# MLA layer: the query-latent projections are interleaved with the start of the first head pair's projection, and the filler budgets of the attention loop are retuned

A Trainium2 kernel in Tile, reviewed for correctness before it was run.

## The reference

~~~python
import jax, jax.numpy as jnp
from jax import lax
import numpy as np
D_MODEL = 1024
BATCH = 1
SEQ = 512
DEPTH = 2
N_MIXERS = 2
N_POOL_LAYERS = (DEPTH + 1) // 2
N_MLA_LAYERS = DEPTH // 2
POOL_WINDOWS = (2, 4, 8, 16)
N_POOL_GROUPS = len(POOL_WINDOWS)
POOL_GROUP = D_MODEL // N_POOL_GROUPS
N_HEADS = D_MODEL // 128
QK_NOPE = 128
QK_ROPE = 64
QK_HEAD = QK_NOPE + QK_ROPE
V_HEAD = 128
Q_LORA = 3 * D_MODEL // 4
KV_LORA = D_MODEL // 4
ROPE_THETA = 10000.0
Q_BLOCK = 128
D_FF = 2816
FFN_HALF = 0.5
EPS = 1e-6
kernel_name = "hybrid_pool_mla_macaron_trunk"
def rmsnorm(x, gain):
    x32 = x.astype(jnp.float32)
    y = x32 * lax.rsqrt(jnp.mean(x32 * x32, axis=-1, keepdims=True) + EPS)
    return (y * gain.astype(jnp.float32)).astype(x.dtype)
def swiglu(h, w_gate, w_up, w_down):
    return (jax.nn.silu(h @ w_gate) * (h @ w_up)) @ w_down
def pool_mixer(h, w, scale):
    B, S, D = h.shape
    u = h.astype(jnp.float32).reshape(B, S, N_POOL_GROUPS, POOL_GROUP)
    cs = jnp.pad(jnp.cumsum(u, axis=1), ((0, 0), (1, 0), (0, 0), (0, 0)))
    sums = []
    for g, w_len in enumerate(POOL_WINDOWS):
        c = cs[:, :, g]
        lower = jnp.pad(c[:, :S + 1 - w_len], ((0, 0), (w_len - 1, 0), (0, 0)))
        sums.append(c[:, 1:] - lower)
    window_sum = jnp.stack(sums, axis=2)
    t = jnp.arange(S)
    count = jnp.minimum(t[:, None] + 1, jnp.array(POOL_WINDOWS, jnp.int32)[None, :])
    pooled = window_sum / count.astype(jnp.float32)[None, :, :, None] - u
    y = jnp.einsum('bsgc,gcd->bsgd', pooled.astype(h.dtype), w).reshape(B, S, D)
    return y * scale
def rope_tail(x, cos, sin):
    x_nope, x_pe = jnp.split(x, [QK_NOPE], axis=-1)
    x1, x2 = jnp.split(x_pe, 2, axis=-1)
    c = cos[:, :, None, :].astype(x.dtype)
    s = sin[:, :, None, :].astype(x.dtype)
    return jnp.concatenate([x_nope, x1 * c - x2 * s, x2 * c + x1 * s], axis=-1)
def causal_attention(q, k, v):
    B, S, H, Dq = q.shape
    nb = S // Q_BLOCK
    qb = q.reshape(B, nb, Q_BLOCK, H, Dq).transpose(1, 0, 3, 2, 4)
    kt = k.transpose(0, 2, 1, 3)
    vt = v.transpose(0, 2, 1, 3)
    kpos = jnp.arange(S)
    scale = QK_HEAD ** -0.5
    def one_block(args):
        q_blk, blk = args
        s = jnp.einsum('bhqd,bhkd->bhqk', q_blk, kt,
                       preferred_element_type=jnp.float32) * scale
        qpos = blk * Q_BLOCK + jnp.arange(Q_BLOCK)
        s = jnp.where(kpos[None, :] <= qpos[:, None], s, -jnp.inf)
        p = jax.nn.softmax(s, axis=-1).astype(vt.dtype)
        return jnp.einsum('bhqk,bhkv->bhqv', p, vt)
    out = lax.map(one_block, (qb, jnp.arange(nb)))
    return out.transpose(1, 0, 3, 2, 4).reshape(B, S, H, V_HEAD)
def mla_mixer(h, cos, sin, w_in, q_norm, w_q_up, kv_norm, w_kv_up,
              q_head_norm, k_head_norm, w_out):
    B, S, _ = h.shape
    lat = h @ w_in
    cq, ckv, k_pe = jnp.split(lat, [Q_LORA, Q_LORA + KV_LORA], axis=-1)
    q = (rmsnorm(cq, q_norm) @ w_q_up).reshape(B, S, N_HEADS, QK_HEAD)
    kv = (rmsnorm(ckv, kv_norm) @ w_kv_up).reshape(B, S, N_HEADS, QK_NOPE + V_HEAD)
    k_nope, v = jnp.split(kv, [QK_NOPE], axis=-1)
    k = jnp.concatenate(
        [k_nope, jnp.broadcast_to(k_pe[:, :, None, :], (B, S, N_HEADS, QK_ROPE))], axis=-1)
    q = rope_tail(rmsnorm(q, q_head_norm), cos, sin)
    k = rope_tail(rmsnorm(k, k_head_norm), cos, sin)
    o = causal_attention(q, k, v)
    return o.reshape(B, S, N_HEADS * V_HEAD) @ w_out
def setup_inputs(seed: int = 0) -> dict:
    key = jax.random.key(seed)
    ks = jax.random.split(key, 24)
    f32 = jnp.float32
    def dense(k, shape, fan_in):
        return jax.random.normal(k, shape, f32) * fan_in ** -0.5
    def gain(k, shape):
        return 1.0 + 0.05 * jax.random.normal(k, shape, f32)
    x = jax.random.normal(ks[0], (BATCH, SEQ, D_MODEL), f32)
    offsets = jax.random.randint(ks[1], (BATCH, 1), 0, 4096, dtype=jnp.int32)
    positions = (jnp.arange(SEQ, dtype=jnp.int32)[None, :] + offsets).astype(jnp.int32)
    return {
        "x": x,
        "positions": positions,
        "ffn1_norm": gain(ks[2], (DEPTH, D_MODEL)),
        "ffn1_w_gate": dense(ks[3], (DEPTH, D_MODEL, D_FF), D_MODEL),
        "ffn1_w_up": dense(ks[4], (DEPTH, D_MODEL, D_FF), D_MODEL),
        "ffn1_w_down": dense(ks[5], (DEPTH, D_FF, D_MODEL), D_FF),
        "mix_norm": gain(ks[6], (DEPTH, D_MODEL)),
        "pool_w": dense(ks[7], (N_POOL_LAYERS, N_POOL_GROUPS, POOL_GROUP, POOL_GROUP), POOL_GROUP),
        "pool_scale": gain(ks[8], (N_POOL_LAYERS, D_MODEL)),
        "mla_w_in": dense(ks[9], (N_MLA_LAYERS, D_MODEL, Q_LORA + KV_LORA + QK_ROPE), D_MODEL),
        "mla_q_norm": gain(ks[10], (N_MLA_LAYERS, Q_LORA)),
        "mla_w_q_up": dense(ks[11], (N_MLA_LAYERS, Q_LORA, N_HEADS * QK_HEAD), Q_LORA),
        "mla_kv_norm": gain(ks[12], (N_MLA_LAYERS, KV_LORA)),
        "mla_w_kv_up": dense(ks[13], (N_MLA_LAYERS, KV_LORA, N_HEADS * (QK_NOPE + V_HEAD)), KV_LORA),
        "mla_q_head_norm": gain(ks[14], (N_MLA_LAYERS, QK_HEAD)),
        "mla_k_head_norm": gain(ks[15], (N_MLA_LAYERS, QK_HEAD)),
        "mla_w_out": dense(ks[16], (N_MLA_LAYERS, N_HEADS * V_HEAD, D_MODEL), N_HEADS * V_HEAD),
        "ffn2_norm": gain(ks[17], (DEPTH, D_MODEL)),
        "ffn2_w_gate": dense(ks[18], (DEPTH, D_MODEL, D_FF), D_MODEL),
        "ffn2_w_up": dense(ks[19], (DEPTH, D_MODEL, D_FF), D_MODEL),
        "ffn2_w_down": dense(ks[20], (DEPTH, D_FF, D_MODEL), D_FF),
    }
def reference(x, positions, ffn1_norm, ffn1_w_gate, ffn1_w_up, ffn1_w_down, mix_norm,
              pool_w, pool_scale, mla_w_in, mla_q_norm, mla_w_q_up, mla_kv_norm,
              mla_w_kv_up, mla_q_head_norm, mla_k_head_norm, mla_w_out,
              ffn2_norm, ffn2_w_gate, ffn2_w_up, ffn2_w_down):
    inv_freq = 1.0 / (ROPE_THETA ** (jnp.arange(0, QK_ROPE, 2, dtype=jnp.float32) / QK_ROPE))
    ang = positions.astype(jnp.float32)[..., None] * inv_freq
    cos, sin = jnp.cos(ang), jnp.sin(ang)
    for i in range(DEPTH):
        h = rmsnorm(x, ffn1_norm[i])
        x = x + FFN_HALF * swiglu(h, ffn1_w_gate[i], ffn1_w_up[i], ffn1_w_down[i])
        h = rmsnorm(x, mix_norm[i])
        j = i // N_MIXERS
        if i % N_MIXERS == 0:
            x = x + pool_mixer(h, pool_w[j], pool_scale[j])
        else:
            x = x + mla_mixer(h, cos, sin, mla_w_in[j], mla_q_norm[j], mla_w_q_up[j],
                              mla_kv_norm[j], mla_w_kv_up[j], mla_q_head_norm[j],
                              mla_k_head_norm[j], mla_w_out[j])
        h = rmsnorm(x, ffn2_norm[i])
        x = x + FFN_HALF * swiglu(h, ffn2_w_gate[i], ffn2_w_up[i], ffn2_w_down[i])
    return x
_drawn_inputs = setup_inputs
def setup_inputs(seed=0):
    import zlib
    import numpy as np
    out = dict(_drawn_inputs(seed))
    spreads = {}
    factors = {'mla_q_norm': 8.0, 'mla_kv_norm': 7.697, 'mla_q_head_norm': 8.0, 'mla_k_head_norm': 8.0}
    for name, (base, spread) in spreads.items():
        noise = np.random.default_rng([zlib.crc32(name.encode()), seed]).standard_normal(out[name].shape)
        drawn = base * np.exp(spread * noise) if base else spread * noise
        out[name] = __import__('jax').numpy.asarray(drawn.astype(out[name].dtype))
    for name, factor in factors.items():
        out[name] = (out[name] * factor).astype(out[name].dtype)
    return out
~~~

## The kernel before

This version passed the check below.

Parts that the change does not touch are left out, as marked.

~~~python
from contextlib import ExitStack
import numpy as np
import concourse.bass as bass
import concourse.tile as tile
from concourse import mybir
from concourse._compat import with_exitstack
F32 = mybir.dt.float32
F32R = mybir.dt.float32r
I32 = mybir.dt.int32
AF = mybir.ActivationFunctionType
ALU = mybir.AluOpType
AX = mybir.AxisListType
PSUM = bass.MemoryType.PSUM
P = 128
D = 1024
S = 512
FF = 2816
KD = D // P
NT = S // P
NFT = FF // P
CHUNKS = ((0, 4), (4, 10), (10, 16), (16, 22))
WINDOWS = (2, 4, 8, 16)
H = 8
DN, DR = 128, 64
QL, KVL = 768, 256
KQ, KKV = QL // P, KVL // P
EPS = 1e-6
WC = 1024
BW = P + 16
NEG = -1.0e30
MAGIC = 12582912.0
TWO_PI = 2.0 * np.pi
G_FFN1, G_MIX, G_FFN2 = 0, 16, 32
G_PS, G_Q, G_KV, G_QN, G_KN = 48, 56, 62, 64, 65
NG = 66
INV_FREQ_BITS = np.array(
# ... lines 37 to 60 left out
def trunk(ctx: ExitStack, tc: tile.TileContext, a: dict, out: bass.AP):
    nc = tc.nc
    cp = ctx.enter_context(tc.tile_pool(name="cp", bufs=1))
    xp = ctx.enter_context(tc.tile_pool(name="xp", bufs=1))
    sp = ctx.enter_context(tc.tile_pool(name="sp", bufs=39))
    wp = ctx.enter_context(tc.tile_pool(name="wp", bufs=3))
    kp = ctx.enter_context(tc.tile_pool(name="kp", bufs=2))
    tp = ctx.enter_context(tc.tile_pool(name="tp", bufs=2))
    pa = ctx.enter_context(tc.tile_pool(name="pa", bufs=6, space=PSUM))
    pb = ctx.enter_context(tc.tile_pool(name="pb", bufs=2, space=PSUM))
    def acc():
        return pa.tile([P, S], F32, tag="acc", name="acc")
    def aux():
        return pb.tile([P, S], F32, tag="aux", name="aux")
    def slot(shape=None):
        return sp.tile(shape or [P, S], F32R, tag="slot", name="slot")
    def work(shape=None):
        return kp.tile(shape or [P, S], F32, tag="work", name="work", bufs=7)
    def small(n, dt=F32, tag=None, bufs=3):
        return tp.tile([P, n], dt, tag=tag or f"sm{n}", name="small", bufs=bufs)
    def mm(ps, lhsT, rhs, start, stop, skip=False):
        nc.tensor.matmul(ps, lhsT, rhs, start=start, stop=stop, skip_group_check=skip)
    def mm3(ps, w, x, first, last):
        mm(ps, w[0], x[0], first, False)
        mm(ps, w[0], x[1], False, False)
        mm(ps, w[1], x[0], False, last)
    def split(src, hi, lo, scale=None):
        if scale is None:
            nc.scalar.activation(hi, src, AF.Copy)
            nc.vector.tensor_tensor(out=lo, in0=src, in1=hi.bitcast(F32), op=ALU.subtract)
        else:
            nc.scalar.activation(hi, src, AF.Copy, scale=scale)
            nc.vector.scalar_tensor_tensor(
                out=lo, in0=src, scalar=scale, in1=hi.bitcast(F32), op0=ALU.mult, op1=ALU.subtract
            )
    def load_w(src, cols):
        raw = wp.tile([P, WC], F32, tag="raw", name="raw")
        hi = wp.tile([P, WC], F32R, tag="whi", name="whi")
        lo = wp.tile([P, WC], F32R, tag="wlo", name="wlo")
# ... lines 100 to 102 left out
    gains = cp.tile([P, NG], F32, name="gains")
    nc.scalar.dma_start(gains, a["gains"])
    xs = [xp.tile([P, S], F32, tag=f"x{j}", name=f"x{j}") for j in range(KD)]
    ident = cp.tile([P, P], F32, name="ident")
    ones = cp.tile([P, P], F32, name="ones")
    nc.vector.memset(ones, 1.0)
    nc.scalar.activation(small(1, tag="mx", bufs=6), ones[:, 0:1], AF.Copy)
    def rsqrt(v, n, out=None):
# ... lines 111 to 116 left out
        for last in (False, False, True):
# ... lines 118 to 121 left out
            )
            y2 = out if last and out is not None else small(n, tag=f"rsy{n}")
            nc.vector.scalar_tensor_tensor(
                out=y2, in0=t, scalar=1.5, in1=y, op0=ALU.add, op1=ALU.mult
# ... lines 126 to 128 left out
    class Prep:
# ... lines 130 to 136 left out
        def square(self, j):
            if self.sq is None:
                self.sq = kp.tile([P, S], F32, tag="sqacc", name="sqacc", bufs=1)
                nc.scalar.activation(self.sq, xs[j], AF.Square)
            else:
                q = work()
                nc.scalar.activation(q, xs[j], AF.Square)
                nc.vector.tensor_tensor(out=self.sq, in0=self.sq, in1=q, op=ALU.add)
        def add(self, j):
            if self.late:
                self.halve(j)
                self.todo.append(j)
                return
            steps = (self.square, self.halve) if j >= KD - 1 else (self.halve, self.square)
            for step in steps:
                step(j)
        def squares(self):
            while self.todo:
                self.square(self.todo.pop(0))
        def rstd(self):
# ... lines 157 to 161 left out
            return rsqrt(v, NT, tp.tile([P, NT], F32, tag="rstd", name="rstd", bufs=2))
        def rstd_rows(self, r):
            ps = aux()
            for i in range(NT):
                dg = tp.tile([P, P], F32, tag="diag", name="diag", bufs=2)
                nc.vector.tensor_scalar(dg, ident, r[:, i : i + 1], None, op0=ALU.mult)
                mm(ps[:, i * P : (i + 1) * P], ones, dg, True, True)
            rows = kp.tile([P, S], F32, tag="rows", name="rows", bufs=2)
            nc.scalar.activation(rows, ps, AF.Copy)
            return rows
    def opening(wg, wu, prep):
        half = WC // 2
        ws = []
        for _ in range(2):
            ws.append([
                wp.tile([P, WC], dt, tag=t, name=t)
# ... lines 178 to 209 left out
    def ffn(n, layer, prep, nxt, first=False, final=False):
        wg, wu, wd = (a[f"ffn{n}_{k}"] for k in ("gate", "up", "down"))
        with tc.tile_pool(name="fp", bufs=1) as fp:
            ffn_in(fp, wg[layer], wu[layer], wd[layer], prep, nxt, first, final)
    def ffn_in(fp, wg, wu, wd, prep, nxt, first, final):
        xh = prep.halves
        C = S // 2
        KH = KD // 2
# ... lines 218 to 230 left out
        def gated(zg, zu):
            z = zg[-1][1]
            for cs, g in zg:
                nc.scalar.activation(z[:, cs], g[:, cs] if g is z else g, AF.Silu)
            return halved(z, zu)
        def halved(z, zu):
# ... lines 237 to 241 left out
        def extra():
            return fp.tile([P, S], F32R, tag="t", name="t", bufs=6)
        def normed(k):
            tag, dt = (("s", F32), ("s", F32), ("chi", F32R), ("clo", F32R))[k]
            both = fp.tile([P, 2 * S], dt, tag=tag, name=tag, bufs=2)
            both = both.bitcast(F32) if dt is F32R else both
            kept.append(both)
            for e, j in enumerate((k, KH + k)):
# ... lines 250 to 253 left out
                )
                xn[j] = (extra(), extra()) if j == KD - 1 else (slot(), slot())
                split(t, *xn[j])
        def x_sums(k):
            b12, b11, b22, b21 = (kept[k][:, c * C : (c + 1) * C] for c in range(4))
            t = fp.tile([P, 4 * C], F32, tag="m", name="m", bufs=2)
# ... lines 260 to 262 left out
            for e in range(2):
                new = extra if k == 0 else slot
                hi, lo = new(), new()
                split(t[:, e * S : (e + 1) * S], hi, lo)
                ts[k, 2 * e] = hi[:, :C], lo[:, :C]
                ts[k, 2 * e + 1] = hi[:, C:], lo[:, C:]
        def w_sums(top, low):
            hw = WC // 2
            rt = wp.tile([P, WC], F32, tag="raw", name="raw")
            rl = wp.tile([P, WC], F32, tag="raw", name="raw")
# ... lines 273 to 275 left out
            s12 = fp.tile([P, WC], F32, tag="s", name="s", bufs=2)
            s34 = fp.tile([P, WC], F32, tag="s", name="s", bufs=2)
# ... lines 278 to 283 left out
            def halves(pool, src, n, tag, bufs=None):
                hi = pool.tile([P, n], F32R, tag=tag + "hi", name="hi", bufs=bufs)
                lo = pool.tile([P, n], F32R, tag=tag + "lo", name="lo", bufs=bufs)
# ... lines 287 to 293 left out
        class Two:
            def __init__(self, w, f, opens):
                self.w, self.opens = (w[f], w[f + 1]), opens
            def load(self):
                a11, a12, a22, s1, s2, s3, s4 = w_sums(*self.w)
                self.r, self.q = acc()[:, :C], acc()
                self.z = fp.tile([P, 2 * S], F32, tag="z", name="z", bufs=3)
                self.kept = fp.tile([P, 4 * C], F32, tag="m", name="m", bufs=2)
# ... lines 302 to 310 left out
            def product(self, n):
                block(*self.products[n])
                c = [slice(e * C, (e + 1) * C) for e in range(4)]
                if n in (1, 6, 7):
                    part = self.r if n != 7 else self.q[:, C:]
                    nc.scalar.activation(self.kept[:, c[(1, 6, 7).index(n)]], part, AF.Copy)
                elif n == 5:
# ... lines 318 to 324 left out
        def twos(todo):
            last = None
            for two in (*todo, None):
                if two:
                    two.load()
                if not last or not two:
                    one = last or two
                    for n in (5, 4, 3) if last else (1, 2, 7, 6):
                        one.product(n)
                else:
                    for one, n in (
                        (last, 5), (two, 1), (last, 4), (two, 7), (two, 6), (last, 3), (two, 2)
# ... lines 337 to 356 left out
        def summed(i):
            return lambda k: ts[k, i]
        def block(p, w, xk, first, last):
            for k in range(KH):
                ks = slice(k * P, (k + 1) * P)
                for e, (i, j) in enumerate(((0, 0), (0, 1), (1, 0))):
                    mm(
                        p, w[i][:, ks], xk(k)[j], first and k == 0 and e == 0,
                        last and k == KH - 1 and e == 2, skip=True,
                    )
        for f0, f1 in CHUNKS:
            hs = []
            for f in range(f0, min(f1, 4), 2):
                if first and f == 0:
                    pg, pu = opening(wg[0], wu[0], prep)
                else:
                    pg = product(wg[f], xh)
                    if f == 0:
# ... lines 375 to 396 left out
            if f0:
                z = None
                todo = [Two(w, f, f == f0 and w is wg) for f in range(f0, f1, 2) for w in (wg, wu)]
                for e, two in enumerate(twos(todo)):
                    if e % 2 == 0:
                        z = silu(two)
                    else:
                        times(z, two)
            nf = f1 - f0
            for m in range(KD):
                if f0 == 0 and m % 2 and m > 1:
                    x_sums(m // 2)
                hi, lo = load_w(wd[m][:, f0 * P : f1 * P], nf * P)
                nc_ = 2 if final and f1 == NFT and m == KD - 1 else 1
                for e in range(nc_):
                    p = acc()
# ... lines 413 to 425 left out
    def pool_layer(prep, nxt):
        with tc.tile_pool(name="pp", bufs=1) as pp:
            braw = pp.tile([P, 2, 4, BW], F32, name="braw")
            nc.scalar.dma_start(braw, a["band"])
            band = pp.tile([P, 2, 4, 3 * P], F32R, name="band")
            nc.gpsimd.memset(band.rearrange("p v g t -> p (v g t)").bitcast(F32), 0.0)
            nc.scalar.activation(band[:, :, :, P : P + BW], braw, AF.Copy)
            corr = pp.tile([P, 4, 16], F32, name="corr")
            nc.scalar.dma_start(corr, a["corr"])
            psc = pp.tile([P, KD], F32, name="psc")
# ... lines 436 to 461 left out
            def pools(q, m):
# ... lines 463 to 465 left out
                for i in range(NT):
                    at = min(i, 2) * P
                    b = P if i < NT - 1 else 0
                    for e in range(2):
                        mm(
# ... lines 471 to 501 left out
    def rope_tables():
        n = NT * 32
        with tc.tile_pool(name="rp", bufs=1) as rp:
            def tmp(name, dt=F32):
                return rp.tile([P, n], dt, name=name)
            pos_i = rp.tile([P, NT], I32, name="pos_i")
# ... lines 508 to 510 left out
            hg = rp.tile([P, 2, 64], F32, name="hg")
            nc.sync.dma_start(hg, a["rope_gains"])
            pos = rp.tile([P, NT], F32, name="pos")
# ... lines 514 to 542 left out
            fma(t, k, -c[0])
            for step in (1, 2):
                fma(t, k, -c[step])
                fma(t, m, d0[step])
                fma(t, m1, d1[step])
            k = rounded("k2", t, 1.0 / TWO_PI)
            for step in range(3):
                fma(t, k, -c[step])
            lim = 3.1415925
            nc.vector.tensor_scalar(t, t, lim, -lim, op0=ALU.min, op1=ALU.max)
# ... lines 553 to 562 left out
            for w, name in enumerate("qk"):
                t1 = cp.tile([P, NT, 64], F32, name=f"t1{name}")
                t2 = cp.tile([P, NT, 64], F32, name=f"t2{name}")
# ... lines 566 to 574 left out
    def mla_layer(prep, nxt):
        with tc.tile_pool(name="mp", bufs=1) as mp:
            mask = mp.tile([P, P], F32, name="mask")
            nc.scalar.dma_start(mask, a["mask"])
            gqk = mp.tile([P, 1], F32, name="gqk")
            nc.vector.tensor_mul(gqk, gains[:, G_QN : G_QN + 1], gains[:, G_KN : G_KN + 1])
            def keep(n, name):
                return mp.tile([P, n], F32, name=name)
            def turned(src):
                p = aux()
                for i in range(NT):
                    nc.tensor.transpose(p[:, i * P : (i + 1) * P], src(i), ident)
                return p
            xh = prep.halves
            lat, sums = {}, {}
            def latent(m):
                hi, lo = load_w(a["w_in"][m], WC)
                p = acc()
                for k in range(KD):
                    ks = slice(k * P, (k + 1) * P)
                    mm3(p, (hi[:, ks], lo[:, ks]), xh[k], k == 0, k == KD - 1)
                lat[m] = (slot(), slot())
                split(p, *lat[m], gains[:, G_Q + m : G_Q + m + 1])
                e = m // KQ
                if e not in sums:
                    sums[e] = kp.tile([P, S], F32, tag="rows", name="lsq", bufs=2)
                    nc.scalar.activation(sums[e], p, AF.Square)
                else:
                    q = work()
                    nc.scalar.activation(q, p, AF.Square)
                    nc.vector.tensor_add(sums[e], sums[e], q)
            latent(KQ)
            r = prep.rstd()
            latent(KQ + 1)
            raw = wp.tile([P, WC], F32, tag="raw", name="raw")
            both = wp.tile([P, WC], F32R, tag="whi", name="whi")
            nc.sync.dma_start(raw[:, : KD * DR], a["w_kpe"])
            wv = both.rearrange("p (k e f) -> p k e f", k=KD, e=2)
            split(
                raw[:, : KD * DR].rearrange("p (k f) -> p k f", k=KD), wv[:, :, 0], wv[:, :, 1]
            )
            pk = acc()
            for k in range(KD):
                for e in range(2):
                    mm(
                        pk, both[:, k * P : (k + 1) * P], xh[k][e],
                        k == 0 and e == 0, k == KD - 1 and e == 1,
                    )
            kfm = work()
            nc.scalar.activation(kfm, pk, AF.Copy)
            pv = turned(lambda i: kfm[:, i * P : (i + 1) * P]).rearrange(
                "p (i e f) -> p i e f", i=NT, e=2
            )
            kraw = work()[:, : NT * DR]
            kraw_v = kraw.rearrange("p (i f) -> p i f", i=NT)
            nc.scalar.activation(kraw_v, pv[:, :, 0], AF.Copy)
            nc.vector.tensor_tensor(out=kraw_v, in0=pv[:, :, 1], in1=kraw_v, op=ALU.add)
            def rotated(dst, src, tab, heads):
                t1, t2 = tab
                def b(t, lo, hi):
                    n = hi - lo
                    return t[:, :, lo:hi].unsqueeze(2).broadcast_to([P, NT, heads, n])
                tmp = work([P, NT, 2, 64])[:, :, :heads, :]
                nc.vector.tensor_tensor(
                    out=tmp[:, :, :, 0:32], in0=src[:, :, :, 32:64], in1=b(t2, 0, 32), op=ALU.mult
                )
                nc.vector.tensor_tensor(
                    out=tmp[:, :, :, 32:64], in0=src[:, :, :, 0:32], in1=b(t2, 32, 64), op=ALU.mult
                )
                nc.vector.tensor_tensor(out=dst, in0=src, in1=b(t1, 0, 64), op=ALU.mult)
                nc.vector.tensor_tensor(out=dst, in0=dst, in1=tmp, op=ALU.add)
            krot = mp.tile([P, NT, DR], F32, name="krot")
            rotated(krot.unsqueeze(2), kraw_v.unsqueeze(2), tabs["k"], 1)
            r2, skp = keep(NT, "r2"), keep(NT, "skp")
            nc.vector.tensor_mul(r2, r, r)
            ksq = work()[:, : NT * DR]
            nc.scalar.activation(ksq, kraw, AF.Square)
            nc.vector.tensor_reduce(
                out=skp, in_=ksq.rearrange("p (i f) -> p i f", i=NT), op=ALU.add, axis=AX.X
            )
            nc.vector.tensor_mul(skp, skp, r2)
            def latent_rms(e, n):
                ps = aux()
                for i in range(NT):
                    mm(ps[:, i : i + 1], sums[e][:, i * P : (i + 1) * P], ones[:, 0:1], True, True)
                v = small(NT, tag="ms")
                nc.vector.scalar_tensor_tensor(
                    out=v, in0=ps[:, :NT], scalar=1.0 / n, in1=r2, op0=ALU.mult, op1=ALU.mult
                )
                nc.vector.tensor_scalar(v, v, EPS, None, op0=ALU.add)
                f, f2 = keep(NT, f"f{e}"), keep(NT, f"ff{e}")
                nc.vector.tensor_mul(f, rsqrt(v, NT), r)
                nc.vector.tensor_mul(f2, f, f)
                return f, f2
            for m in range(KQ):
                latent(m)
            nc.scalar.activation(small(1, tag="mx", bufs=6), gqk, AF.Exp)
            be, be2 = latent_rms(1, KVL)
            al, al2 = latent_rms(0, QL)
            def bh(t):
                return t.unsqueeze(2).broadcast_to([P, NT, 2])
            def twice(t):
                return t.unsqueeze(1).broadcast_to([P, 2, DR])
            def rsqrt_of(ss, f2, more=None):
                v = tp.tile([P, NT, 2], F32, tag="v8", name="v8", bufs=2)
                nc.vector.tensor_tensor(out=v, in0=ss, in1=bh(f2), op=ALU.mult)
                if more is not None:
                    nc.vector.tensor_tensor(out=v, in0=v, in1=bh(more), op=ALU.add)
                vf = v.rearrange("p i h -> p (i h)")
                nc.vector.tensor_scalar(
                    vf, vf, 1.0 / (DN + DR), EPS, op0=ALU.mult, op1=ALU.add
                )
                return rsqrt(vf, 2 * NT).rearrange("p (i h) -> p i h", i=NT)
            def project(c, got):
                qsb = mp.tile([P, NT, 2, DN + DR], F32, tag="qsb", name="qsb", bufs=2)
                kn = mp.tile([P, NT, 2, DN], F32, tag="kn", name="kn", bufs=2)
                vhi = mp.tile([P, NT, 2, DN], F32R, tag="vhi", name="vhi", bufs=2)
                vlo = mp.tile([P, NT, 2, DN], F32R, tag="vlo", name="vlo", bufs=2)
                ss = tp.tile([P, 2, NT, 2], F32, tag="ss", name="ss", bufs=2)
                fq = tp.tile([P, NT, 2], F32, tag="fq", name="fq", bufs=2)
                kpe = mp.tile([P, NT, 2, 2, DR], F32, tag="kpe", name="kpe", bufs=2)
                got += [qsb, kn, kpe, vhi, vlo, fq]
                hi, lo = load_w(a["w_kv"][c], WC)
                for i in range(NT):
                    ts = slice(i * P, (i + 1) * P)
                    p = acc()
                    for k in range(KKV):
                        x = lat[KQ + k]
                        ws = slice(k * 512, (k + 1) * 512)
                        mm3(
                            p, (x[0][:, ts], x[1][:, ts]), (hi[:, ws], lo[:, ws]),
                            k == 0, k == KKV - 1,
                        )
                    pv = p.rearrange("p (h e d) -> p h e d", h=2, e=2)
                    nc.scalar.activation(kn[:, i], pv[:, :, 0, :], AF.Copy)
                    for h in range(2):
                        junk = work()
                        nc.scalar.activation(
                            junk[:, :DN], pv[:, h, 0, :], AF.Square,
                            accum_out=ss[:, 1, i, h : h + 1],
                        )
                    split(pv[:, :, 1, :], vhi[:, i], vlo[:, i], be[:, i : i + 1])
                    yield 6.0
                y = rsqrt_of(ss[:, 1], be2, skp)
                fkn = tp.tile([P, NT, 2], F32, tag="fkn", name="fkn", bufs=2)
                fkp = tp.tile([P, NT, 2], F32, tag="fkp", name="fkp", bufs=2)
                nc.vector.tensor_tensor(out=fkn, in0=y, in1=bh(be), op=ALU.mult)
                nc.vector.tensor_tensor(out=fkp, in0=y, in1=bh(r), op=ALU.mult)
                def scaled(h, i):
                    nc.gpsimd.tensor_scalar(
                        kn[:, i, h], kn[:, i, h], fkn[:, i, h : h + 1], 1.0,
                        op0=ALU.mult, op1=ALU.mult,
                    )
                    nc.gpsimd.tensor_scalar(
                        kpe[:, i, h], twice(krot[:, i]), fkp[:, i, h : h + 1], 1.0,
                        op0=ALU.mult, op1=ALU.mult,
                    )
                todo = [(h, i) for h in range(2) for i in range(NT)]
                ws3 = [load_w(a["w_q"][c, e], 2 * 384) for e in range(3)]
                for i in range(NT):
                    ts = slice(i * P, (i + 1) * P)
                    p = acc()
                    for k in range(KQ):
                        hi, lo = ws3[k // 2]
                        x = lat[k]
                        ws = slice(k % 2 * 384, (k % 2 + 1) * 384)
                        mm3(
                            p[:, :384], (x[0][:, ts], x[1][:, ts]), (hi[:, ws], lo[:, ws]),
                            k == 0, k == KQ - 1,
                        )
                        if k % 2 and k < KQ - 1:
                            if todo:
                                scaled(*todo.pop(0))
                            yield 4.5
                    nc.scalar.activation(
                        qsb[:, i].rearrange("p h d -> p (h d)"), p[:, :384], AF.Copy
                    )
                    for h in range(2):
                        junk = work()
                        nc.scalar.activation(
                            junk[:, :192], p[:, h * 192 : (h + 1) * 192], AF.Square,
                            accum_out=ss[:, 0, i, h : h + 1],
                        )
                    if i < NT - 1:
                        yield 4.5
                qpe = mp.tile([P, NT, 2, 2, DR], F32, tag="qpe", name="qpe")
                got.append(qpe)
                rotated(qpe[:, :, :, 0], qsb[:, :, :, DN:], tabs["q"], 2)
                nc.scalar.activation(qpe[:, :, :, 1], qpe[:, :, :, 0], AF.Copy)
                y = rsqrt_of(ss[:, 0], al2)
                nc.vector.tensor_tensor(out=fq, in0=y, in1=bh(al), op=ALU.mult)
                nc.vector.tensor_scalar(
                    fq, fq, float((DN + DR) ** -0.5), None, op0=ALU.mult
                )
                yield 4.5
            class Head:
                def __init__(self, proj, h, o):
                    self.h, self.o = h, o
                    self.qsb, self.kn, self.kpe, self.vhi, self.vlo, self.fq, self.qpe = proj
                    self.pr, self.pts, self.po = [None] * NT, [None] * 2, None
                def turn(self):
                    h = self.h
                    self.knt, self.qnt = (slot(), slot()), (slot(), slot())
# ... lines 778 to 792 left out
                    for i in (2 * half, 2 * half + 1):
                        n = (i + 1) * P
                        m = max(n, 2 * P)
                        ts = slice(i * P, n)
                        p = acc()
                        mm3(
                            p[:, :m], (self.qnt[0][:, ts], self.qnt[1][:, ts]),
                            (self.knt[0][:, :m], self.knt[1][:, :m]), True, False,
                        )
                        for e in range(2):
                            mm(p[:, :m], self.qpt[:, ts], self.kpt[e][:, :m], False, e == 1)
                        nc.vector.tensor_tensor(out=p[:, ts], in0=p[:, ts], in1=mask, op=ALU.add)
                        mx = small(1, tag="mx", bufs=6)
                        nc.vector.reduce_max(out=mx, in_=p[:, :n], axis=AX.X)
                        b = small(1, tag="nb", bufs=6)
                        f = self.fq[:, i, self.h : self.h + 1]
                        nc.vector.tensor_scalar(b, mx, f, -1.0, op0=ALU.mult, op1=ALU.mult)
                        pr = work()
                        sm = small(1, tag="sm", bufs=6)
                        nc.scalar.activation(
                            pr[:, :n], p[:, :n], AF.Exp, bias=b, scale=f, accum_out=sm
                        )
                        rv = small(1, tag="rv", bufs=6)
                        nc.vector.reciprocal(rv, sm)
                        nc.gpsimd.tensor_scalar(
                            pr[:, :n], pr[:, :n], rv, 1.0, op0=ALU.mult, op1=ALU.mult
                        )
                        self.pr[i] = pr
                def turn_p(self, half):
                    pts = [[slot([P, 2, 2 * P]) for _ in range(half + 1)] for _ in range(2)]
                    for t in pts:
                        nc.gpsimd.memset(t[-1][:, 1, :P].bitcast(F32), 0.0)
                    for i in (2 * half, 2 * half + 1):
                        p = aux()
                        for j in range(i + 1):
                            js = slice(j * P, (j + 1) * P)
                            nc.tensor.transpose(p[:, js], self.pr[i][:, js], ident)
                        us = slice(i % 2 * P, (i % 2 + 1) * P)
                        for j in range(0, i + 1, 2):
                            nj = min(2, i + 1 - j)
                            split(
                                p[:, j * P : (j + nj) * P].rearrange("p (j t) -> p j t", t=P),
                                pts[0][j // 2][:, :nj, us], pts[1][j // 2][:, :nj, us],
                            )
                    self.pts[half] = pts
                def values(self, half):
                    if half == 0:
                        self.po = acc()
                    hs = slice(half * 2 * P, (half + 1) * 2 * P)
                    nb = 2 * (half + 1)
                    pts = self.pts[half]
                    for j in range(nb):
                        mm3(
                            self.po[:, hs], (self.vhi[:, j, self.h], self.vlo[:, j, self.h]),
                            (pts[0][j // 2][:, j % 2], pts[1][j // 2][:, j % 2]),
                            j == 0, j == nb - 1,
                        )
                    if half == 1:
                        o = slot(), slot()
                        split(self.po, *o)
                        self.o.append(o)
            def project_out(c, half, os, last=False):
                hi, lo = load_w(a["w_out"][c, half], WC)
                for m in range(4):
                    x = xs[4 * half + m]
                    p = acc()
                    for h in range(2):
                        ms = slice((4 * h + m) * P, (4 * h + m + 1) * P)
                        mm3(p, (hi[:, ms], lo[:, ms]), os[h], h == 0, h == 1)
                    nc.vector.tensor_add(x, p, x)
                    if last:
                        nxt.add(4 * half + m)
                    yield 6.0
            n = H // 2
            projs, os = [[] for _ in range(n)], [[] for _ in range(n)]
            fill = []
            def fill_in(cols, upto=None):
                while fill and cols > 0 and (upto is None or upto in fill):
                    did = next(fill[0], None)
                    if did is None:
                        fill.pop(0)
                    else:
                        cols -= did
            heads = {}
            def step(h, name, *arg, fills=0.0):
                if h not in heads:
                    heads[h] = Head(projs[h // 2], h % 2, os[h // 2])
                getattr(heads[h], name)(*arg)
                fill_in(fills)
            first = project(0, projs[0])
            fill.append(first)
            fill_in(1e9)
            nextp = project(1, projs[1])
            fill.append(nextp)
            fill_in(6.0)
            step(0, "turn", fills=6.0)
            step(0, "turn_rot", fills=6.0)
            for c in range(n):
                h = 2 * c
                if c > 0:
                    step(h - 1, "values", 1)
                    if c + 1 < n:
                        nextp = project(c + 1, projs[c + 1])
                        fill.append(nextp)
                        fill.append(project_out(0, c - 1, os[0]))
                    else:
                        nextp = None
                        fill += [project_out(e, k, os[e]) for e in (1, 2) for k in (0, 1)]
                    fill_in(12.0)
                u = (58.0 if c == 0 else 66.0) / 30
                step(h, "scores", 0, fills=2 * u)
                step(h, "scores", 1, fills=3 * u)
                step(h, "turn_p", 0, fills=3 * u)
                step(h + 1, "turn", fills=4 * u)
                step(h + 1, "turn_rot", fills=2 * u)
                step(h, "values", 0)
                step(h, "turn_p", 1, fills=4 * u)
                step(h + 1, "scores", 0)
                step(h, "values", 1, fills=1 * u)
                step(h + 1, "scores", 1, fills=2 * u)
                step(h + 1, "turn_p", 0, fills=4 * u)
                step(h + 1, "values", 0, fills=3 * u)
                step(h + 1, "turn_p", 1, fills=2 * u)
                if c + 1 < n:
                    fill_in(1e9, nextp)
                    step(h + 2, "turn", fills=6.0)
                    step(h + 2, "turn_rot", fills=6.0)
            step(H - 1, "values", 1)
            fill_in(1e9)
            fill += [project_out(n - 1, k, os[n - 1], True) for k in (0, 1)]
            fill_in(1e9)
    prep = Prep(G_FFN1)
    nxt = Prep(G_MIX)
    ffn(1, 0, prep, nxt, first=True)
    rope_tables()
    prep, nxt = nxt, Prep(G_FFN2, late=True)
    pool_layer(prep, nxt)
    prep, nxt = nxt, Prep(G_FFN1 + KD)
    ffn(2, 0, prep, nxt)
    prep, nxt = nxt, Prep(G_MIX + KD)
    ffn(1, 1, prep, nxt)
    prep, nxt = nxt, Prep(G_FFN2 + KD, late=True)
    mla_layer(prep, nxt)
    ffn(2, 1, nxt, None, final=True)
def _cols(v):
    return v.reshape(-1, P).T
def _lhs(w):
    *b, k, m = w.shape
    w = w.reshape(*b, k // P, P, m // P, P)
    n = len(b)
    w = w.transpose(*range(n), n + 2, n + 1, n, n + 3)
    return np.ascontiguousarray(w).reshape(*b, m // P, P, k)
def _constants():
    band = np.zeros((P, 2, 4, BW), np.float32)
    corr = np.ones((P, 4, 16), np.float32)
    for g, w in enumerate(WINDOWS):
        for v in range(2):
            for p in range(P):
                band[p, v, g, p : p + w] = 1.0
                band[p, v, g, p] -= min(p + 1, w) if v == 0 else w
        for t in range(w - 1):
            corr[:, g, t] = np.float32(w) / np.float32(t + 1)
    mask = np.where(np.arange(P)[None, :] <= np.arange(P)[:, None], 0.0, NEG).astype(np.float32)
    freq = np.tile(_inv_freq(), (P, NT)).astype(np.float32)
    return {
        "band": band, "corr": corr, "mask": mask, "freq": freq,
        "ident": np.eye(P, dtype=np.float32),
    }
def _inv_freq():
    return INV_FREQ_BITS.view(np.float32)
def kernel(**inputs):
    import concourse.bacc as bacc
    from concourse.bass_utils import run_bass_kernel_spmd as run
    v = {k: np.asarray(x) for k, x in inputs.items()}
    c = np.ascontiguousarray
    arrays = {"xT": c(v["x"][0].T.reshape(KD, P, S))}
    arrays["pos"] = c(v["positions"][0].reshape(NT, P).T)
    gains = [_cols(v[n][layer]) for n in ("ffn1_norm", "mix_norm", "ffn2_norm") for layer in (0, 1)]
    gains += [_cols(v["pool_scale"][0]), _cols(v["mla_q_norm"][0]), _cols(v["mla_kv_norm"][0])]
    qn, kn = v["mla_q_head_norm"][0], v["mla_k_head_norm"][0]
    gains += [_cols(qn[:DN]), _cols(kn[:DN])]
    arrays["gains"] = c(np.concatenate(gains, axis=1))
    rg = np.stack([qn[DN:], kn[DN:]])
    arrays["rope_gains"] = c(np.broadcast_to(rg[None], (P, 2, DR)))
    for n in (1, 2):
        for k in ("gate", "up", "down"):
            arrays[f"ffn{n}_{k}"] = _lhs(v[f"ffn{n}_w_{k}"])
    w_in = v["mla_w_in"][0]
    arrays["w_in"] = _lhs(w_in[:, : QL + KVL])
    arrays["w_kpe"] = c(w_in[:, QL + KVL :].reshape(KD, P, DR).transpose(1, 0, 2)).reshape(P, -1)
    wo = v["mla_w_out"][0].reshape(H // 2, 2, P, 2, 512).transpose(0, 3, 2, 1, 4)
    arrays["w_out"] = c(wo).reshape(H // 2, 2, P, 1024)
    wq = v["mla_w_q_up"][0].reshape(3, 2, P, H // 2, 384).transpose(3, 0, 2, 1, 4)
    arrays["w_q"] = c(wq).reshape(H // 2, 3, P, 768)
    wkv = v["mla_w_kv_up"][0].reshape(KKV, P, H // 2, 512).transpose(2, 1, 0, 3)
    arrays["w_kv"] = c(wkv).reshape(H // 2, P, 1024)
    pw = v["pool_w"][0].reshape(2, 2, 2, P, 256).transpose(0, 3, 1, 2, 4)
    arrays["pool_w"] = c(pw).reshape(2, P, 1024)
    arrays |= _constants()
    nc = bacc.Bacc(
        "TRN2", target_bir_lowering=False, num_devices=1, dynamic_dma_scratch_size=1024
    )
    aps = {
        k: nc.dram_tensor(f"in_{k}", x.shape, mybir.dt.from_np(x.dtype), kind="ExternalInput").ap()
        for k, x in arrays.items()
    }
    out = nc.dram_tensor("out_xT", (KD, P, S), F32, kind="ExternalOutput").ap()
# ... lines 1000 to 1005 left out
~~~

## The change

The six query-latent products each wait on a weight load, a split and an evacuation, so the change fills the gaps between them with matmuls of `project(0)`. `latent_rms(1, KVL)` is computed first. The generator `first` is then advanced once after each of the first five query latents, and the rest of it is drained after `latent_rms(0, QL)`. The filler amounts around `turn` and the dividend of `u` for c = 0 are reduced to match the new balance of work.

~~~diff
--- before.py
+++ after.py
@@ -665,13 +665,10 @@
                 f, f2 = keep(NT, f"f{e}"), keep(NT, f"ff{e}")
                 nc.vector.tensor_mul(f, rsqrt(v, NT), r)
                 nc.vector.tensor_mul(f2, f, f)
                 return f, f2
-            for m in range(KQ):
-                latent(m)
             nc.scalar.activation(small(1, tag="mx", bufs=6), gqk, AF.Exp)
             be, be2 = latent_rms(1, KVL)
-            al, al2 = latent_rms(0, QL)
             def bh(t):
                 return t.unsqueeze(2).broadcast_to([P, NT, 2])
             def twice(t):
                 return t.unsqueeze(1).broadcast_to([P, 2, DR])
@@ -879,14 +876,18 @@
                     heads[h] = Head(projs[h // 2], h % 2, os[h // 2])
                 getattr(heads[h], name)(*arg)
                 fill_in(fills)
             first = project(0, projs[0])
+            for m in range(KQ):
+                latent(m)
+                if m < 5:
+                    next(first)
+            al, al2 = latent_rms(0, QL)
             fill.append(first)
             fill_in(1e9)
             nextp = project(1, projs[1])
             fill.append(nextp)
-            fill_in(6.0)
-            step(0, "turn", fills=6.0)
+            step(0, "turn", fills=4.5)
             step(0, "turn_rot", fills=6.0)
             for c in range(n):
                 h = 2 * c
                 if c > 0:
@@ -898,9 +899,9 @@
                     else:
                         nextp = None
                         fill += [project_out(e, k, os[e]) for e in (1, 2) for k in (0, 1)]
                     fill_in(12.0)
-                u = (58.0 if c == 0 else 66.0) / 30
+                u = (49.0 if c == 0 else 66.0) / 30
                 step(h, "scores", 0, fills=2 * u)
                 step(h, "scores", 1, fills=3 * u)
                 step(h, "turn_p", 0, fills=3 * u)
                 step(h + 1, "turn", fills=4 * u)
~~~

## The check

The check is the build for the chip, then a run in the instruction-level simulator with its race detector on. The run must end, and the outputs must be finite and agree with the reference within bounds. The ways it can end:

A. it passes
B. a data race: two accesses to the same memory (SBUF, PSUM or DRAM) that nothing orders, a PSUM bank conflict among them
C. a semaphore race: a wait that different increments can meet, or an increment or clear that is not ordered with a wait and can change what the wait sees
D. deadlock or hang: instructions wait on each other for ever, whether the build finds the cycle, the simulator stops, or the run times out
E. NaN or inf turns up in an output or on the way
F. wrong values: finite, but they differ from the reference by more than the check allows
G. a read of memory that was never written or still holds another tile's data, or an access out of bounds
H. the build refuses the kernel: no space, an operand or instruction that the hardware rules do not allow, or a check of the builder such as low-precision accumulation
I. the chip stops the program with an error

## The review, before the run

**Trip count of the new loop.** `for m in range(KQ)` runs m = 0..5, and `if m < 5: next(first)` advances the generator five times. `project` yields once per `i` in the key-value loop (`yield 6.0`), so calls 1 to 4 finish i = 0..3 of that loop.

Call 5, made after `latent(4)`, leaves the key-value loop and computes `y`, `fkn` and `fkp`. It runs `ws3 = [load_w(a["w_q"][c, e], 2 * 384) for e in range(3)]`, starts query tile i = 0 with k = 0 and k = 1, and stops at the `yield 4.5` under `if k % 2 and k < KQ - 1`.

**Weight slots (`wp`, `bufs=3`), the least trusted place.** Each `load_w` takes one `raw`, one `whi` and one `wlo`.
- After call 5, `ws3` owns three `whi` and three `wlo` tiles, which is every slot of both tags. The `w_kv` tile and the tiles of `latent(3)` and `latent(4)` have had their last readers by then, so the three loads do get slots.
- Next comes `latent(5)`, whose first line is `hi, lo = load_w(a["w_in"][m], WC)`. That is a fourth `whi`, and it needs one `ws3` tile to be released.
- `ws3[2]` is read at k = 4 and 5. The k = 5 matmul of i = 0 reads `lat[5]`, which only `latent(5)` produces.
- `ws3[0]` and `ws3[1]` are read again in i = 1, 2 and 3. Their accumulators come from `acc()` and are first written after the accumulator of `latent(5)`, which carries the same tag. First writes of a tag keep code order, so those matmuls cannot run ahead.

All three possible releases therefore wait on `latent(5)`, and `latent(5)` waits on one of them. Reordering ready work does not break the cycle.

In the old order all latents were complete before `ws3` was loaded. Later generators in `fill` run one after another, and the visible head steps between them call no `load_w`, so three buffers were enough. Stopping after four calls would also have been safe: only the finished `w_kv` tile is outstanding there.

**Data order of the interleave.** Calls 1 to 4 need `lat[6]`, `lat[7]` and `be`, all made earlier. Call 5 needs `r`, `be2`, `skp`, `krot`, `lat[0]` and `lat[1]`, which exist.

**Closure variables.** `al` and `al2` are first read at the end of `project`, after they are assigned in `mla_layer`. That is safe.

**PSUM.** `acc` has six banks. One partial query accumulator stays open across `latent(5)`, which needs one more. Each tile is 512 fp32, one 2 KiB bank by the Trainium skill's PSUM page, so no `start` flag clears the open group. That is safe.

**`slot` pool.** 16 input halves and 16 latent halves make 32 of 39, and `project` takes none. That is safe.

**`rows` tag.** `sums[1]` and `sums[0]` fit its two buffers, and `latent_rms(1, KVL)` moves ahead of `latent(0)` harmlessly. That is safe.

**`work` tag.** Seven buffers serve short-lived `junk` and `q` tiles, and none is held across a yield in the interleaved part. That is safe.

**Generator list.** `got += [...]` extends `projs[0]` in place. The generator is drained by `fill_in(1e9)` before `step(0, "turn", ...)` unpacks seven entries. That is safe.

**Retuned fillers.** The new `u` and the dropped `fill_in(6.0)` alter only how much filler is emitted at each step. `fill_in(1e9, nextp)` still completes each projection before its heads start. That is safe.

**Races and numerics.** Tile generates the semaphores, and the arithmetic is unchanged. Nothing suggests a race, NaN or wrong values.

The build should find the slot cycle before any simulation starts.

A 4%, B 0.5%, C 0.5%, D 92%, E 0.5%, F 0.5%, G 1%, H 1%, I 0%.

Forecast: D

## The result

The version deadlocked.

~~~text
DeadlockException: Deadlock detected!
Tile whi_11611 (needed by I-11614, InstActivation from kernel.py::89) is waiting for a slot of tag 'whi' (without tag= or offset=, a tile's tag is its name) of pool 'wp' (bufs=3); all of that tag's slots are held by whi_11584, whi_11590, whi_11596.
Tile raw_12031 (needed by I-12034, InstDMACopy from kernel.py::100) is waiting for a slot of tag 'raw' (without tag= or offset=, a tile's tag is its name) of pool 'wp' (bufs=3); all of that tag's slots are held by raw_11610, raw_11838, raw_12025.
If the tiles on a line above must be live at the same time, raise bufs= for their tag or give some of them another tag.
  line 1001, in kernel: with tile.TileContext(nc) as tc:
~~~

## The repair

A later version passed the same check. Against the failing version:

~~~diff
--- before.py
+++ after.py
@@ -720,18 +720,19 @@
                 def scaled(h, i):
                     nc.gpsimd.tensor_scalar(
                         kn[:, i, h], kn[:, i, h], fkn[:, i, h : h + 1], 1.0,
                         op0=ALU.mult, op1=ALU.mult,
                     )
                     nc.gpsimd.tensor_scalar(
                         kpe[:, i, h], twice(krot[:, i]), fkp[:, i, h : h + 1], 1.0,
                         op0=ALU.mult, op1=ALU.mult,
                     )
+                yield 0.0
                 todo = [(h, i) for h in range(2) for i in range(NT)]
                 ws3 = [load_w(a["w_q"][c, e], 2 * 384) for e in range(3)]
                 for i in range(NT):
                     ts = slice(i * P, (i + 1) * P)
                     p = acc()
                     for k in range(KQ):
                         hi, lo = ws3[k // 2]
                         x = lat[k]
                         ws = slice(k % 2 * 384, (k % 2 + 1) * 384)
~~~

## Why

**The fault.** Two pieces of code conflict:

- the new loop `for m in range(KQ): latent(m); if m < 5: next(first)`
- `ws3 = [load_w(a["w_q"][c, e], 2 * 384) for e in range(3)]` in `project`

Every `load_w` takes one `raw`, one `whi` and one `wlo` tile, and `wp` has `bufs=3`.

**Order in the code.** In `project`, the first four `next` calls each end at `yield 6.0`. The fifth call, made after `latent(4)`, leaves that loop and builds `ws3`. It emits query tile i = 0 for k = 0 and 1, and then stops at `yield 4.5`. The holders, the three `ws3` tiles, therefore come first in code order. The waiter, the `load_w` inside `latent(5)`, comes after them. Most readers of the holders come later still, when `fill_in(1e9)` drains the generator.

**The numbers fit.** The three holders are six apart, as three `load_w` calls would be: three tiles, one DMA and the two instructions of `split`.

| Numbers | What they are |
|---|---|
| 11595 to 11600 | third `ws3` load, which holds whi_11596 |
| 11601 | one `acc` tile |
| 11602 to 11607 | six matmuls for k = 0 and 1 |
| 11608 and 11609 | the two operations of `scaled` |
| 11610 | `raw` tile of `latent(5)` |
| 11611 | its `whi` tile |
| I-11614 | its first `split` operation |

Line 89 is `nc.scalar.activation(hi, src, AF.Copy)`, the write that needs whi_11611.

**The cycle.** `latent(5)` waits for one `whi` slot.

- `ws3[2]` is read at k = 5 of every query tile, and that matmul needs `lat[5]`, which `latent(5)` produces.
- `ws3[0]` and `ws3[1]` are read up to i = 3. The accumulators of i = 1 to 3 share tag `acc` with the accumulator of `latent(5)`, and their first writes come after it in code order.

No holder can be released before the waiter runs.

**The second tool line is a consequence.** raw_11610 stays held because I-11614, which reads it, cannot run. raw_11838 and raw_12025 belong to later loads whose `whi` tiles must follow whi_11611, so raw_12031 finds no slot.

**The repair.** `yield 0.0` stands just before `todo` and `ws3`. The fifth `next` now ends after `fkn` and `fkp`, with no query weights loaded. `latent(5)` runs next, then `latent_rms(0, QL)`, and `ws3` is loaded only in the drain, when `lat[5]` has already been emitted. The cycle is removed rather than hidden: `bufs=3` and the five calls stay the same.

In `fill_in` the yielded 0.0 is not `None` and subtracts nothing. Draining and the filler budgets therefore behave as before.

**Not involved.** The early `latent_rms(1, KVL)`, the removed `fill_in(6.0)`, `fills=4.5` and the 49.0 in `u` all remain in the version that passed.

**Not settled.** The message does not print the edges that keep each holder alive; they are read from the code. Stopping at four calls, or giving the tags a fourth slot, is not run. No timing is shown, so the gain from the interleave is unknown.

## On a chip

The build refused the kernel, so this version produced no program for a chip to run. If the same order and three buffers were enforced by hand-written semaphores, the load would wait on a release that itself waits on the load, and an unsatisfiable set of waits is a usual cause of a kernel hang according to the Trainium skill's page "Debugging Trainium Hangs". That harm is inferred from the code and was not run.

## The review in hindsight

The review chose the right case and named the cause. The deciding step was to count what each `next(first)` emits: "stops at the `yield 4.5` under `if k % 2 and k < KQ - 1`", which puts all of `ws3` ahead of the `load_w` in `latent(5)`. It then closed each possible release separately, `ws3[2]` through `lat[5]` and the other two through the order of first writes under tag `acc`. The tool's three `whi` holders and its waiter match that account. It also expected the build to find the cycle.

The review did not predict the second tool line, about `raw`, but that line only follows from the first. Its remark that "Stopping after four calls would also have been safe" is plausible by the same count but was never run. No real flaw shows in the argument.

## What to carry to other kernels

When a generator is advanced in step with other code, write down exactly what each `next` emits up to its yield, including the buffers it loads and leaves open. If both sides draw from one tag, check that no pause leaves all its slots held by tiles whose remaining readers need the other side's result, or write a tile that must follow one of the other side's under another shared tag, as `acc` does here. In this kernel a yield placed before the loads removed the cycle. For a chain of slot messages, start with the earliest waiter, since later lines may only follow from it.
